# A change to a kernel

A Trainium2 kernel in Tile. Each change is traced through the code before it is run; then its result is given, and at the end why.

## The inputs

From the reference program:

~~~python
D_MODEL = 1024
BATCH = 1
SEQ = 1024
DEPTH = 2
GRID_W = 64
BLOCK_Q = 128
CHUNK = 128
ROPE_THETA = 10000.0
EPS = 1e-6
A_HEADS = 8
A_KV_HEADS = 2
A_HEAD_DIM = 64
A_WIDTH = A_HEADS * A_HEAD_DIM
A_KV_WIDTH = A_KV_HEADS * A_HEAD_DIM
B_GROUPS = 4
B_GROUP_DIM = 128
B_WIDTH = B_GROUPS * B_GROUP_DIM
M_HEADS = 4
M_HEAD_DIM = 128
M_WIDTH = M_HEADS * M_HEAD_DIM
MEM_LEN = 256
N_BRANCH = 3
BRANCH_WIDTH = 512
IN_SPLITS = (A_WIDTH, A_KV_WIDTH, A_KV_WIDTH, A_WIDTH,
             B_WIDTH, B_WIDTH, B_WIDTH,
             M_WIDTH, M_WIDTH,
             N_BRANCH * D_MODEL)
IN_WIDTH = sum(IN_SPLITS)
kernel_name = "hybrid_gqa_gmlp_memory_encoder"
_first_inputs = setup_inputs
_narrow_inputs = setup_inputs
~~~

The reference program's inputs, by name, type and shape:

~~~text
x: float32 [1, 1024, 1024]
mem: float32 [1, 256, 1024]
norm_g: float32 [2, 1024]
w_in: float32 [2, 1024, 6912]
q_norm_g: float32 [2, 64]
k_norm_g: float32 [2, 64]
sg_ln_g: float32 [2, 512]
sg_ln_b: float32 [2, 512]
w_s: float32 [2, 4, 128, 128]
b_s: float32 [2, 4, 128]
mem_norm_g: float32 [2, 1024]
w_mem_kv: float32 [2, 1024, 1024]
w_br: float32 [2, 3, 512, 1024]
w_out: float32 [2, 1024, 1024]
final_g: float32 [1024]
~~~

## The kernel

This version passes the check below.

~~~python
from contextlib import ExitStack
import concourse.bass as bass
import concourse.tile as tile
from concourse import mybir
from concourse.masks import make_identity
from concourse._compat import with_exitstack
F32 = mybir.dt.float32
F32R = mybir.dt.float32r
AF = mybir.ActivationFunctionType
ALU = mybir.AluOpType
AX = mybir.AxisListType
PSUM = bass.MemoryType.PSUM
P = 128
T = 1024
D = 1024
NT = T // P
KT = D // P
DEPTH = 2
EPS = 1e-6
GRID_W = 64
MEM = 256
NB = 3
IN_W = 6912
Q0, K0, V0, ZA0, UB0, VB0, ZB0, QM0, ZM0, G0 = 0, 512, 640, 768, 1280, 1792, 2304, 2816, 3328, 3840
MOVING = {1: "b11", 2: "b21", 3: "b22", 4: "t4", 5: "t1", 6: "t2", 7: "t3"}
PLACE = {1: -1, 6: 1, 2: 2, 7: 4, 5: 5, 4: 7, 3: 10}
EARLY = 4
AHEAD = 7
LEAD = 3
@with_exitstack
def trunk(ctx, tc, x_in, mem, norm_g, w_in, q_norm_g, k_norm_g, sg_ln_g, sg_ln_b, w_s, b_s,
          mem_norm_g, w_mem_kv, w_br, w_out, final_g, rope_t, out):
    nc = tc.nc
    const = ctx.enter_context(tc.tile_pool(name="const", bufs=1))
    slp = ctx.enter_context(tc.tile_pool(name="slp", bufs=15))
    wp = ctx.enter_context(tc.tile_pool(name="wp", bufs=8))
    rawp = ctx.enter_context(tc.tile_pool(name="rawp", bufs=2))
    b2p = ctx.enter_context(tc.tile_pool(name="b2p", bufs=18))
    sm = ctx.enter_context(tc.tile_pool(name="sm", bufs=4))
    dram = ctx.enter_context(tc.tile_pool(name="dram", bufs=1, space=bass.MemoryType.DRAM))
    ps_t = ctx.enter_context(tc.tile_pool(name="ps_t", bufs=2, space=PSUM))
    ps_m = ctx.enter_context(tc.tile_pool(name="ps_m", bufs=1, space=PSUM))
    def slab(shape=(P, 4, 512), dt=F32R):
        return slp.tile(list(shape), dt, name="s8", tag="s8")
    def wt(shape=(P, 4, 256), dt=F32R):
        return wp.tile(list(shape), dt, name="wt", tag="wt")
    def b2(dt=F32, shape=(P, 512)):
        return b2p.tile(list(shape), dt, name="b2", tag="b2")
    wide = [None]
    def psS(dt=F32):
        return wide[0].tile([P, 1024], dt, name="psS", tag="psS")
    def psB(dt=F32):
        return wide[0].tile([P, 512], dt, name="psB", tag="psB")
    scope = [ctx.enter_context(ExitStack())]
    def banks(n):
        scope[0].close()
        wide[0] = scope[0].enter_context(tc.tile_pool(name="ps%d" % n, bufs=n, space=PSUM, reuse_waits="tile"))
    def psT(dt=F32):
        return ps_t.tile([P, 512], dt, name="psT", tag="psT")
    def psM(dt=F32):
        return ps_m.tile([P, 512], dt, name="psM", tag="psM")
    def psA(dt=F32):
        return ps_m.tile([P, 512], dt, name="psA", tag="psA")
    def f32(ap):
        return ap.bitcast(F32)
    def pe(op):
        tc.stamp_issue_order_token(op.ins, "pe")
    def dma(out, in_):
        nc.sync.dma_start(out=out, in_=in_)
    eye = b2()[:, :P]
    make_identity(nc, eye)
    identr = const.tile([P, P], F32R, name="identr")
    nc.vector.tensor_copy(identr, eye)
    ident = f32(identr)
    mhalf = const.tile([P, 8], F32, name="mhalf")
    nc.vector.memset(mhalf, -0.5)
    def dt_(name, shape):
        return dram.tile(list(shape), F32, name=name)
    x_mid = dt_("x_mid", (T, D))
    def mm3(ps, sh, sl, mh, ml, start, stop, skip=False):
        pe(nc.tensor.matmul(ps, sh, mh, start=start, stop=False, skip_group_check=skip))
        pe(nc.tensor.matmul(ps, sh, ml, start=False, stop=False, skip_group_check=skip))
        pe(nc.tensor.matmul(ps, sl, mh, start=False, stop=stop, skip_group_check=skip))
    def turn(out, in_, idn=None):
        pe(nc.tensor.transpose(out, in_, ident if idn is None else idn))
    def split(h, l, src, scale=None, lo=None):
        lo = lo or nc.vector
        if scale is None:
            nc.scalar.copy(h, src)
            lo.tensor_tensor(out=l, in0=src, in1=f32(h), op=ALU.subtract)
        else:
            nc.scalar.activation(h, src, AF.Copy, scale=scale)
            return nc.vector.scalar_tensor_tensor(out=l, in0=src, scalar=scale, in1=f32(h),
                                                  op0=ALU.mult, op1=ALU.subtract)
    def rstd_of(ss, n, width):
        r = sm.tile([P, n], F32, name="rstd", tag="rstd%d" % n)
        with tc.high_priority(offset=300):
            nc.gpsimd.tensor_scalar(out=r, in0=ss, scalar1=1.0 / width, scalar2=EPS, op0=ALU.mult, op1=ALU.add)
            nc.gpsimd.tensor_tensor(out=r, in0=r, in1=mhalf[:, :n], op=ALU.pow)
        return r
    def rms_rows(x, gb, out=None):
        dump = wt((P, D), F32)
        ss = sm.tile([P, 1], F32, name="ss", tag="ss1")
        nc.scalar.activation(dump, x, AF.Square, accum_out=ss)
        r = rstd_of(ss, 1, D)
        nc.vector.scalar_tensor_tensor(out=x if out is None else out, in0=x, scalar=r, in1=gb, op0=ALU.mult, op1=ALU.mult)
    def fetch(src, c0, ncol, nk=KT, k0=0):
        raw = rawp.tile([P, nk, ncol], F32, name="raw", tag="raw")
        dma(raw, src[k0 * P:(k0 + nk) * P, c0:c0 + ncol].rearrange("(k p) n -> p k n", p=P))
        return raw
    def split_w(raw, lo=None):
        w = wt([P, 2] + [int(n) for n in raw.shape[1:]])
        tc.stamp_issue_order_token(nc.scalar.copy(w[:, 0], raw).ins, "cast")
        (lo or nc.gpsimd).tensor_tensor(out=w[:, 1], in0=raw, in1=f32(w[:, 0]), op=ALU.subtract)
        return w[:, 0], w[:, 1]
    kv_d = [dt_("kv_d%d" % l, (4, P, 4, MEM)) for l in range(DEPTH)]
    raw_kv = []
    wanted = [(l, n) for l in range(DEPTH) for n in range(4)]
    def get_kv():
        if wanted:
            l, n = wanted.pop(0)
            raw_kv.append(fetch(w_mem_kv[l], n * 256, 256))
    def memory(l):
        gb = wt((P, D), F32)
        rows = slab((P, 2, D), F32)
        dma(rows[:, 0], mem[0, :P])
        dma(gb, mem_norm_g[l].partition_broadcast(P))
        dma(rows[:, 1], mem[0, P:2 * P])
        yield
        for mt in range(2):
            rms_rows(rows[:, mt], gb)
        mTh, mTl = slab((P, KT, MEM)), slab((P, KT, MEM))
        for mt in range(2):
            for i in range(2):
                pt = psT()
                for j in range(4):
                    turn(pt[:, j * P:(j + 1) * P], rows[:, mt, (4 * i + j) * P:(4 * i + j + 1) * P])
                m = slice(mt * P, (mt + 1) * P)
                k = slice(4 * i, 4 * i + 4)
                split(mTh[:, k, m], mTl[:, k, m], pt.rearrange("p (k t) -> p k t", k=4))
        yield
        for n in range(4):
            raw = raw_kv.pop(0)
            get_kv()
            W = [split_w(raw[:, i:i + 2], nc.vector if i % 4 else nc.gpsimd) for i in range(0, KT, 2)]
            for j in range(2):
                ps = psB()[:, :256]
                c = slice(j * P, (j + 1) * P)
                for kt in range(KT):
                    wh, wl = W[kt // 2]
                    if n < 2:
                        mm3(ps, wh[:, kt % 2, c], wl[:, kt % 2, c], mTh[:, kt], mTl[:, kt], kt == 0, kt == KT - 1)
                    else:
                        mm3(ps, mTh[:, kt, c], mTl[:, kt, c], wh[:, kt % 2], wl[:, kt % 2], kt == 0, kt == KT - 1)
                s = b2(F32R, (P, 2, 256))
                split(s[:, 0], s[:, 1], ps)
                if n < 2:
                    dma(kv_d[l][2 * n + j, :, :2].rearrange("p a m -> p a m"), f32(s))
                else:
                    for h in range(2):
                        dma(kv_d[l][2 * (n - 2) + h, :, 2:, c], f32(s[:, :, h * P:(h + 1) * P]))
            yield
    class Tokens:
        def __init__(self):
            self.ops = {}
            self.later = []
        def get(self, name):
            if name not in self.ops:
                self.ops[name] = slab(), slab()
            return self.ops[name]
        def rest(self):
            return [z[2] for z in sorted(self.later, key=lambda z: (("t3", "t1", "t4").index(z[0]), z[1]))]
        def put(self, y, tt):
            c = slice((tt % 4) * P, (tt % 4 + 1) * P)
            pts = []
            for i in range(2):
                pt = psT()
                for j in range(4):
                    turn(pt[:, j * P:(j + 1) * P], y[:, (4 * i + j) * P:(4 * i + j + 1) * P])
                pts.append(pt.rearrange("p (k t) -> p k t", k=4))
            if tt < 4:
                for i, name in enumerate(("b11", "b21")):
                    h, l = self.get(name)
                    split(h[:, :, c], l[:, :, c], pts[i])
                return
            four = (P, 4, P)
            tensor = nc.vector.tensor_tensor
            b12 = b2(F32, four)
            nc.scalar.copy(b12, pts[0])
            h, l = self.get("b22")
            split(h[:, :, c], l[:, :, c], pts[1])
            t1, t2, t3, t4 = (b2(F32, four) for _ in range(4))
            b11, b21 = (tuple(f32(z)[:, :, c] for z in self.get(n)) for n in ("b11", "b21"))
            tensor(out=t3, in0=pts[1], in1=b12, op=ALU.subtract)
            tensor(out=t1, in0=b12, in1=b11[0], op=ALU.subtract)
            tensor(out=t1, in0=t1, in1=b11[1], op=ALU.subtract)
            tensor(out=t2, in0=pts[1], in1=t1, op=ALU.subtract)
            h, l = self.get("t2")
            split(h[:, :, c], l[:, :, c], t2, lo=nc.vector)
            tensor(out=t4, in0=b21[0], in1=t2, op=ALU.subtract)
            tensor(out=t4, in0=t4, in1=b21[1], op=ALU.add)
            def part(name, t):
                def step():
                    h, l = self.get(name)
                    split(h[:, :, c], l[:, :, c], t, lo=nc.gpsimd if name == "t4" else nc.vector)
                self.later.append((name, tt, step))
            for name, t in (("t3", t3), ("t1", t1), ("t4", t4)):
                part(name, t)
    def combos(quad):
        a11, a12, a21, a22 = (quad(j, k) for j in range(2) for k in range(2))
        tensor = nc.vector.tensor_tensor
        def part():
            return b2(F32, (P, 4, P))
        def rest():
            s1, s2 = part(), part()
            tensor(out=s1, in0=a21, in1=a22, op=ALU.add)
            tensor(out=s2, in0=s1, in1=a11, op=ALU.subtract)
            yield 6, split_w(s2)
            s3 = part()
            tensor(out=s3, in0=a11, in1=a21, op=ALU.subtract)
            yield 7, split_w(s3)
            s4 = part()
            tensor(out=s4, in0=a12, in1=s2, op=ALU.subtract)
            yield 5, split_w(s1)
            yield 4, split_w(a22)
            yield 3, split_w(s4)
        return a11, a12, rest()
    zbank = [0]
    class Block:
        def __init__(self, use):
            self.use = use
        def product(self, p, w, h):
            def mm(ps, start):
                for k in range(4):
                    mm3(ps, w[0][:, k], w[1][:, k], h[0][:, k], h[1][:, k], start and k == 0, k == 3, skip=True)
            def add(ps, t, o):
                with tc.high_priority(offset=400):
                    nc.vector.tensor_tensor(out=o, in0=ps, in1=t, op=ALU.add)
            if p == 1:
                self.X = psB()
                mm(self.X, True)
                self.c1 = b2()
                with tc.high_priority(offset=400):
                    nc.scalar.copy(self.c1, self.X)
            elif p == 6:
                self.Y = psB()
                mm(self.Y, True)
                self.u2 = b2()
                add(self.Y, self.c1, self.u2)
            elif p == 2:
                mm(self.X, False)
                self.use(0, 0, self.X, True)
            elif p == 7:
                mm(self.Y, False)
                self.u3 = b2()
                add(self.Y, self.c1, self.u3)
            elif p == 5:
                zbank[0] = 1 - zbank[0]
                self.Z = psM() if zbank[0] else psA()
                mm(self.Z, True)
                add(self.Z, self.u3, self.u3)
                self.use(1, 1, self.u3, False)
            elif p == 4:
                mm(self.Y, False)
                add(self.Y, self.c1, self.c1)
                self.use(1, 0, self.c1, False)
            else:
                mm(self.Z, False)
                add(self.Z, self.u2, self.u2)
                self.use(0, 1, self.u2, False)
    def half(th):
        return slice(th * 512, (th + 1) * 512)
    class Layer:
        def __init__(self, l):
            def d(name, *shape):
                return dt_(f"{name}{l}", shape)
            self.l = l
            self.proj = d("proj_d", 10, P, T)
            self.uz = d("uz_d", 4, P, T)
            self.za = d("za_d", 4, P, T)
            self.zm = d("zm_d", 4, P, T)
            self.qm = d("qm_d", 4, P, 2, T)
            self.g = d("g_d", 3 * KT, P, T)
            self.yb = d("yb_d", 4, P, 2, T)
            self.k = d("k_d", 2, P, 2, T)
            self.v = d("v_d", P, 2, NT, P)
            self.qs = d("qs_d", 2, NT, P, 512)
    def blocks(L):
        def silu2(z):
            t = b2()
            nc.scalar.activation(t, z, AF.Tanh, scale=0.5)
            nc.vector.scalar_tensor_tensor(out=t, in0=t, scalar=1.0, in1=z, op0=ALU.add, op1=ALU.mult)
            return t
        def keep(dst):
            def use(j, th, z, bank):
                if bank:
                    t = b2()
                    nc.scalar.copy(t, z)
                    z = t
                dma(dst[j][:, half(th)], z)
            return use
        def gate(dst):
            def use(j, th, z, bank):
                dma(dst[j][:, half(th)], silu2(z))
            return use
        def both(dst):
            got = {}
            def use(j, th, z, bank):
                got[j, th] = z
                if (0, th) in got and (1, th) in got:
                    a = silu2(got[1, th])
                    u = got[0, th]
                    (nc.gpsimd if th else nc.vector).tensor_tensor(out=a, in0=a, in1=u, op=ALU.mult)
                    dma(dst[:, half(th)], a)
            return use
        def parts(dst):
            def use(j, th, z, bank):
                h, lo = b2(F32R), b2(F32R)
                split(h, lo, z, lo=nc.vector if bank else nc.gpsimd)
                dma(dst[j][:, 0, half(th)], f32(h))
                dma(dst[j][:, 1, half(th)], f32(lo))
            return use
        def logit(dst):
            def use(j, th, z, bank):
                t = b2() if bank else z
                nc.scalar.activation(t, z, AF.Tanh, scale=0.5)
                dma(dst[j][:, half(th)], t)
            return use
        out = [(K0, V0, keep(L.proj[4:6]))]
        out += [(Q0 + i * 256, Q0 + i * 256 + P, keep(L.proj[2 * i:2 * i + 2])) for i in range(2)]
        out += [(UB0 + f * P, ZB0 + f * P, both(L.uz[f])) for f in range(4)]
        out += [(VB0 + i * 256, VB0 + i * 256 + P, keep(L.proj[6 + 2 * i:8 + 2 * i])) for i in range(2)]
        out += [(ZA0 + i * 256, ZA0 + i * 256 + P, gate(L.za[2 * i:2 * i + 2])) for i in range(2)]
        out += [(QM0 + i * 256, QM0 + i * 256 + P, parts(L.qm[2 * i:2 * i + 2])) for i in range(2)]
        out += [(ZM0 + i * 256, ZM0 + i * 256 + P, gate(L.zm[2 * i:2 * i + 2])) for i in range(2)]
        out += [(G0 + i * 256, G0 + i * 256 + P, logit(L.g[2 * i:2 * i + 2])) for i in range(12)]
        return out
    def in_proj(L, H, between, side, closing):
        todo = blocks(L)
        n = len(todo)
        seq = [(b + j, p) for b in range(0, EARLY, 2) for p in (1, 2) for j in range(2)]
        seq += [(b + j, p) for b in range(0, EARLY, 2) for p in (6, 7, 5, 4, 3) for j in range(2)]
        seq += sorted(((b, p) for b in range(EARLY, n) for p in PLACE), key=lambda z: 7 * z[0] + PLACE[z[1]])
        state = [Block(use) for _, _, use in todo]
        src = w_in[L.l]
        loads = [(todo[b][0], todo[b + 1][0]) for b in range(0, EARLY, 2)] + [z[:2] for z in todo]
        raws, rests, ops = [], {}, {}
        def get_raw():
            if loads:
                cols = loads.pop(0)
                raw = rawp.tile([P, KT, 2, P], F32, name="raw", tag="raw")
                if cols[1] == cols[0] + P:
                    dma(raw.rearrange("p k j n -> p k (j n)"), src[:, cols[0]:cols[0] + 2 * P].rearrange("(k p) n -> p k n", p=P))
                else:
                    for j, c in enumerate(cols):
                        dma(raw[:, :, j], src[:, c:c + P].rearrange("(k p) n -> p k n", p=P))
                raws.append(raw)
        def quad(raw):
            return lambda j, k: raw[:, 4 * k:4 * k + 4, j]
        def operand(b, p):
            if b < EARLY and p < 3:
                o = split_w(quad(raws[0])(b % 2, p - 1), nc.vector if p == 2 else nc.gpsimd)
                if b % 2 and p == 2:
                    raws.pop(0)
                    get_raw()
                return o
            if b not in rests:
                rests[b] = combos(quad(raws.pop(0)))
            if p < 3:
                return split_w(rests[b][p - 1])
            q, o = next(rests[b][2])
            assert q == p
            if p == 4:
                get_raw()
            return o
        get_raw()
        get_raw()
        made = 0
        running = []
        for i, (b, p) in enumerate(seq):
            while made < min(i + 1 + AHEAD, len(seq)):
                ops[seq[made]] = operand(*seq[made])
                made += 1
            state[b].product(p, ops.pop((b, p)), H.get(MOVING[p]))
            between(i)
            while side and side[0][0] <= i:
                running.append([i, side.pop(0)[1]])
            if i == len(seq) - 8:
                closing()
            for r in [r for r in running if r[0] <= i][:2]:
                m = next(r[1], None)
                if m is None:
                    running.remove(r)
                else:
                    r[0] = i + m
        assert not running and not side
    class Rope:
        def __init__(self, v, tab, nh, tt, out, sq):
            self.v, self.nh, self.out, self.sq = v, nh, out, sq
            self.cos, self.sin = tab[:, 0, tt], tab[:, 1, tt]
        def heads(self, t):
            return t.rearrange("p (h d) -> p h d", h=self.nh)
        def begin(self):
            nc.scalar.activation(self.sq, self.v, AF.Square)
            nc.vector.tensor_tensor(out=self.heads(self.out), in0=self.heads(self.v),
                                    in1=self.cos.unsqueeze(1).broadcast_to([P, self.nh, 64]), op=ALU.mult)
        def turn(self):
            nh = self.nh
            ss = sm.tile([P, nh], F32, name="ssq", tag="ssq%d" % nh)
            nc.vector.tensor_reduce(out=ss, in_=self.heads(self.sq), axis=AX.X, op=ALU.add)
            self.r = rstd_of(ss, nh, 64)
            v5 = self.v.rearrange("p (h a s f) -> p h a s f", h=nh, a=2, s=2)
            o5 = self.sq.rearrange("p (h a s f) -> p h a s f", h=nh, a=2, s=2)
            s5 = self.sin.rearrange("p (a s f) -> p a s f", a=2, s=2)
            for s in range(2):
                nc.vector.tensor_tensor(out=o5[:, :, :, s], in0=v5[:, :, :, 1 - s],
                                        in1=s5[:, :, s].unsqueeze(1).broadcast_to([P, nh, 2, 16]), op=ALU.mult)
            nc.vector.tensor_tensor(out=self.out, in0=self.out, in1=self.sq, op=ALU.add)
        def end(self):
            t3 = self.heads(self.out)
            nc.vector.tensor_tensor(out=t3, in0=t3, in1=self.r.unsqueeze(2).broadcast_to([P, self.nh, 64]), op=ALU.mult)
            return t3
    def rope_table(tab, gb, cs, scale):
        nc.vector.scalar_tensor_tensor(out=tab[:, 0], in0=cs[:, 0], scalar=scale, in1=gb.unsqueeze(1).broadcast_to([P, NT, 64]),
                                       op0=ALU.mult, op1=ALU.mult)
        g5 = gb.rearrange("p (a s f) -> p a s f", a=2, s=2)
        c5 = cs[:, 1].rearrange("p t (a s f) -> p t a s f", a=2, s=2)
        o5 = tab[:, 1].rearrange("p t (a s f) -> p t a s f", a=2, s=2)
        for a in range(2):
            for s in range(2):
                nc.vector.scalar_tensor_tensor(out=o5[:, :, a, s], in0=c5[:, :, a, s], scalar=scale,
                                               in1=g5[:, a, 1 - s].unsqueeze(1).broadcast_to([P, NT, 16]), op0=ALU.mult, op1=ALU.mult)
    tabs = [None]
    def tables(l):
        cs = wt((P, 2, NT, 64), F32)
        dma(cs, rope_t)
        t = b2()
        gains = [t[:, i * 64:(i + 1) * 64] for i in range(2)]
        dma(gains[0], k_norm_g[l].partition_broadcast(P))
        dma(gains[1], q_norm_g[l].partition_broadcast(P))
        yield 2
        tab = slab((P, 2, 2, NT, 64), F32)
        rope_table(tab[:, 0], gains[0], cs, 1.0)
        rope_table(tab[:, 1], gains[1], cs, 0.125)
        tabs[0] = tab[:, 0], tab[:, 1]
    def qkv(L, tt):
        t = slice(tt * P, (tt + 1) * P)
        qt, kt = b2(F32, (P, 4, P)), b2(F32, (P, 2, P))
        dma(qt, L.proj[0:4, :, t].rearrange("f p t -> p f t"))
        dma(kt, L.proj[4:6, :, t].rearrange("f p t -> p f t"))
        yield 4
        pt = psT()
        for f in range(2):
            turn(pt[:, f * P:(f + 1) * P], kt[:, f])
        kr = b2()
        nc.scalar.copy(kr[:, :256], pt[:, :256])
        pt = psT()
        for f in range(4):
            turn(pt[:, f * P:(f + 1) * P], qt[:, f])
        qr = b2()
        nc.scalar.copy(qr, pt)
        yield 1
        v = kr[:, P:2 * P].rearrange("p (g d) -> p g d", g=2)
        vs = b2(F32R, (P, 2, 2, 64))
        nc.scalar.copy(vs[:, :, 0], v)
        tabk, tabq = tabs[0]
        tmp = b2()
        k = Rope(kr[:, :P], tabk, 2, tt, tmp[:, :P], tmp[:, P:2 * P])
        q = Rope(qr, tabq, 8, tt, b2(), b2())
        k.begin()
        q.begin()
        yield 1
        nc.vector.tensor_tensor(out=vs[:, :, 1], in0=v, in1=f32(vs[:, :, 0]), op=ALU.subtract)
        dma(L.v[:, :, tt], f32(vs).rearrange("p g s d -> p g (s d)"))
        q.turn()
        k.turn()
        yield 1
        q, k = q.end(), k.end()
        yield 1
        ks = b2(F32R, (P, 2, 2, 2, 64))
        for s in range(2):
            nc.scalar.copy(ks[:, :, 0, s], k)
        qs = [b2(F32R, (P, 4, 2, 64)) for _ in range(2)]
        for g in range(2):
            nc.scalar.copy(qs[g][:, :, 0], q[:, 4 * g:4 * g + 4])
        yield 1
        for s in range(2):
            nc.vector.tensor_tensor(out=ks[:, :, 1, s], in0=k, in1=f32(ks[:, :, 0, s]), op=ALU.subtract)
        for g in range(2):
            nc.vector.tensor_tensor(out=qs[g][:, :, 1], in0=q[:, 4 * g:4 * g + 4], in1=f32(qs[g][:, :, 0]), op=ALU.subtract)
        yield 1
        pt = psT(F32R)
        for g in range(2):
            for i in range(2):
                turn(pt[:, (2 * g + i) * P:(2 * g + i + 1) * P], ks[:, g, i].rearrange("p s d -> p (s d)"), identr)
        o = b2(F32R)
        nc.scalar.copy(o, f32(pt))
        for g in range(2):
            dma(L.k[g, :, :, t], f32(o[:, g * 256:(g + 1) * 256]).rearrange("p (i t) -> p i t", i=2))
        yield 1
        for g in range(2):
            pt = psT(F32R)
            for h in range(4):
                turn(pt[:, h * P:(h + 1) * P], qs[g][:, h].rearrange("p s d -> p (s d)"), identr)
            o = b2(F32R)
            nc.scalar.copy(o, f32(pt))
            dma(L.qs[g, tt], f32(o))
    spat = [None]
    def spatial_consts(l):
        c = slab((P, 2048), F32)
        gbb = c[:, :1024].rearrange("p (i n) -> p i n", i=2)
        dma(gbb[:, 0], sg_ln_g[l].partition_broadcast(P))
        dma(gbb[:, 1], sg_ln_b[l].partition_broadcast(P))
        w = b2(F32, (P, 4, P))
        dma(w, w_s[l].rearrange("g p q -> p g q"))
        bs = b2(F32, (P, 4, P))
        dma(bs, b_s[l].partition_broadcast(P))
        yield 2
        pt = psT()
        for g in range(4):
            turn(pt[:, g * P:(g + 1) * P], w[:, g])
        wsT = wt((P, 4, 2, P))
        split(wsT[:, :, 0], wsT[:, :, 1], pt.rearrange("p (g q) -> p g q", g=4))
        spat[0] = gbb, wsT, bs
    def spatial(L, tt):
        t = slice(tt * P, (tt + 1) * P)
        vt, uz = b2(F32, (P, 4, P)), b2(F32, (P, 4, P))
        dma(vt, L.proj[6:10, :, t].rearrange("f p t -> p f t"))
        dma(uz, L.uz[:, :, t].rearrange("f p t -> p f t"))
        yield 4
        gbb, wsT, bs = spat[0]
        v = psT()
        for f in range(4):
            turn(v[:, f * P:(f + 1) * P], vt[:, f])
        st = sm.tile([P, 6], F32, name="st", tag="st")
        nc.vector.bn_stats(st, v)
        mv = sm.tile([P, 2], F32, name="mv", tag="mv")
        nc.vector.bn_aggr(mv, st)
        vn = b2()
        nc.vector.tensor_scalar(out=vn, in0=v, scalar1=mv[:, 0:1], scalar2=None, op0=ALU.subtract)
        r = rstd_of(mv[:, 1:2], 1, 1)
        yield 1
        nc.vector.scalar_tensor_tensor(out=vn, in0=vn, scalar=r, in1=gbb[:, 0], op0=ALU.mult, op1=ALU.mult)
        nc.vector.tensor_tensor(out=vn, in0=vn, in1=gbb[:, 1], op=ALU.add)
        yield 1
        vh, vl = b2(F32R), b2(F32R)
        nc.scalar.copy(vh, vn)
        yield 1
        nc.vector.tensor_tensor(out=vl, in0=vn, in1=f32(vh), op=ALU.subtract)
        yield 1
        m = b2(F32, (P, 4, P))
        for j in range(2):
            mx = psT()
            for g in range(2):
                c = slice((2 * j + g) * P, (2 * j + g + 1) * P)
                o = mx[:, g * 256:(g + 1) * 256]
                pe(nc.tensor.matmul(o, vh[:, c], wsT[:, 2 * j + g], start=True, stop=False))
                pe(nc.tensor.matmul(o[:, :P], vl[:, c], wsT[:, 2 * j + g, 0], start=False, stop=True))
            mx = mx.rearrange("p (g s q) -> p g s q", g=2, s=2)
            mj = m[:, 2 * j:2 * j + 2]
            nc.vector.tensor_tensor(out=mj, in0=mx[:, :, 1], in1=bs[:, 2 * j:2 * j + 2], op=ALU.add)
            nc.vector.tensor_tensor(out=mj, in0=mx[:, :, 0], in1=mj, op=ALU.add)
        nc.vector.tensor_tensor(out=m, in0=m, in1=uz, op=ALU.mult)
        yield 1
        y = b2(F32R, (P, 4, P)), b2(F32R, (P, 4, P))
        nc.scalar.activation(y[0], m, AF.Copy, scale=0.5)
        yield 1
        nc.vector.scalar_tensor_tensor(out=y[1], in0=m, scalar=0.5, in1=f32(y[0]), op0=ALU.mult, op1=ALU.subtract)
        for i in range(2):
            dma(L.yb[:, :, i, t].rearrange("f p t -> p f t"), f32(y[i]))
    def branch(L, n, y, merged, bank=psM, done=lambda d, th: None):
        first = n == 1
        closed = []
        raws = [fetch(w_br[L.l, n], 0, 512, 4)]
        W = {}
        def pieces(d0):
            if d0 < KT and d0 not in W:
                for j in range(2):
                    W[d0 + j] = split_w(raws[d0 // 4][:, :, (d0 % 4 + j) * P:(d0 % 4 + j + 1) * P])
        pieces(0)
        yield
        raws.append(fetch(w_br[L.l, n], 512, 512, 4))
        order = [(d0, th) for d0 in range(0, KT, 2) for th in range(2)]
        if not first:
            order.sort(key=lambda z: z[1])
        for d0, th in order:
            if th or not first:
                pieces(d0 + 2)
            for d in (d0, d0 + 1):
                wh, wl = W[d]
                t = b2()
                dma(t, L.g[n * KT + d][:, half(th)])
                up = bank()
                for kt in range(4):
                    mm3(up, wh[:, kt], wl[:, kt], y[th][0][:, kt], y[th][1][:, kt], kt == 0, kt == 3)
                    if kt < 3:
                        yield
                if first and len(merged) == d0 // 2:
                    merged.append(slab((P, 2, T), F32))
                m = merged[d0 // 2][:, d % 2, half(th)]
                o = m if first else t
                with tc.high_priority(offset=200):
                    op = nc.vector.scalar_tensor_tensor(out=o, in0=t, scalar=1.0, in1=up, op0=ALU.add, op1=ALU.mult)
                if n == 0:
                    tc.stamp_issue_order_token(op.ins, "merge")
                if not first:
                    nc.gpsimd.tensor_tensor(out=m, in0=m, in1=t, op=ALU.add)
                closed.append((d, th))
                if len(closed) > 2:
                    done(*closed.pop(0))
                yield
        for z in closed:
            done(*z)
    def cross(L, after):
        kv = []
        def heads(i):
            s = slab((P, 2, 4, MEM))
            dma(f32(s), kv_d[L.l][2 * i:2 * i + 2].rearrange("h p a m -> p h a m"))
            kv.extend((s[:, 0], s[:, 1]))
        sc = P ** -0.5
        units = [(h, th) for th in range(2) for h in range(4)]
        y = []
        ps = {}
        def load(h, th):
            q = b2(F32R), b2(F32R)
            for i in range(2):
                dma(f32(q[i]), L.qm[h][:, i, half(th)])
            return q
        def scores(i, qh, ql):
            h, th = units[i]
            S = psS()
            for i0 in range(2):
                pair = [(slice(j * P, (j + 1) * P), S[:, j * MEM:(j + 1) * MEM]) for j in (i0, i0 + 2)]
                for t, o in pair:
                    pe(nc.tensor.matmul(o, qh[:, t], kv[h][:, 0], start=True, stop=False))
                    pe(nc.tensor.matmul(o, qh[:, t], kv[h][:, 1], start=False, stop=False))
                for t, o in pair:
                    pe(nc.tensor.matmul(o, ql[:, t], kv[h][:, 0], start=False, stop=True))
            nm = sm.tile([P, 4], F32, name="nm4", tag="nm4")
            nc.vector.tensor_reduce(out=nm, in_=S.rearrange("p (i m) -> p i m", i=4), axis=AX.X, op=ALU.max, negate=True)
            nc.vector.tensor_scalar(out=nm, in0=nm, scalar1=sc, scalar2=None, op0=ALU.mult)
            p = ps[i] = wt((P, T), F32)
            sums = sm.tile([P, 4], F32, name="sums4", tag="sums4")
            for j in range(4):
                o = slice(j * MEM, (j + 1) * MEM)
                nc.scalar.activation(p[:, o], S[:, o], AF.Exp, bias=nm[:, j:j + 1], scale=sc, accum_out=sums[:, j:j + 1])
            nc.vector.reciprocal(sums, sums)
            for j in range(4):
                o = slice(j * MEM, (j + 1) * MEM)
                nc.gpsimd.tensor_scalar(out=p[:, o], in0=p[:, o], scalar1=sums[:, j:j + 1], scalar2=1.0, op0=ALU.mult, op1=ALU.mult)
        def turned(i):
            p = ps.pop(i)
            parts = []
            for mt in range(2):
                pt = psT()
                for j in range(4):
                    turn(pt[:, j * P:(j + 1) * P], p[:, j * MEM + mt * P:j * MEM + (mt + 1) * P])
                parts.append((b2(F32R), b2(F32R)))
                split(*parts[mt], pt)
            return parts
        def values(i, parts):
            h, th = units[i]
            z = b2()
            dma(z, L.zm[h][:, half(th)])
            acc = psA()
            for mt in range(2):
                m = slice(mt * P, (mt + 1) * P)
                mm3(acc, kv[h][:, 2, m], kv[h][:, 3, m], *parts[mt], mt == 0, mt == 1)
            if len(y) == th:
                y.append((slab(), slab()))
            nc.vector.tensor_tensor(out=z, in0=acc, in1=z, op=ALU.mult)
            split(y[th][0][:, h], y[th][1][:, h], z, 0.5)
        def more(n):
            for _ in range(n):
                next(fill, None)
        q = load(*units[0])
        heads(0)
        fill = yield
        heads(1)
        for i in range(len(units) + 1):
            if i < len(units):
                scores(i, *q)
                if i + 1 < len(units):
                    q = load(*units[i + 1])
            more(4)
            if i:
                parts = turned(i - 1)
                more(4)
                values(i - 1, parts)
            if i == len(units) - 1:
                after(y)
        for _ in fill:
            pass
        yield
    def attention(L, fill, after):
        kS = []
        V = None
        def keys(g):
            s = slab((P, 2, T))
            dma(f32(s), L.k[g])
            kS.append(s)
        keys(0)
        qSs = {}
        def query(g, tt):
            q = b2(F32R, (P, 4, P))
            dma(f32(q), L.qs[g, tt].rearrange("p (h t) -> p h t", h=4))
            qSs[g, tt] = q
        query(0, 0)
        V = slab((P, 2, NT, P))
        dma(f32(V), L.v)
        units = [(g, tt, pr) for g in range(2) for tt in range(NT) for pr in range(2)]
        n = len(units)
        pp, chunks, accs, o, y = {}, {}, {}, {}, {}
        def scores(k, hh):
            g, tt, pr = units[k]
            qS = qSs[g, tt]
            h = 2 * pr + hh
            S = psS()
            for b in range(2):
                s = half(b)
                pe(nc.tensor.matmul(S[:, s], qS[:, h], kS[g][:, 0, s], start=True, stop=False))
                pe(nc.tensor.matmul(S[:, s], qS[:, h], kS[g][:, 1, s], start=False, stop=True))
            nm = sm.tile([P, 1], F32, name="nm", tag="nm")
            nc.vector.tensor_reduce(out=nm, in_=S, axis=AX.X, op=ALU.max, negate=True)
            if hh == 0:
                pp[k] = slab((P, 2, T), F32)
            p = pp[k][:, hh]
            sums = sm.tile([P, 1], F32, name="sums", tag="sums")
            nc.scalar.activation(p, S, AF.Exp, bias=nm, accum_out=sums)
            nc.vector.reciprocal(sums, sums)
            nc.gpsimd.tensor_scalar(out=p, in0=p, scalar1=sums, scalar2=1.0, op0=ALU.mult, op1=ALU.mult)
        def turned(G):
            k, c = divmod(G, 4)
            pt = psT()
            for j in range(2):
                for h in range(2):
                    kt = 2 * c + j
                    turn(pt[:, (2 * j + h) * P:(2 * j + h + 1) * P], pp[k][:, h, kt * P:(kt + 1) * P])
            chunks[G] = b2(F32R), b2(F32R)
            with tc.high_priority(offset=100):
                split(*chunks[G], pt)
        def weigh(G):
            k, c = divmod(G, 4)
            g, tt, pr = units[k]
            if c == 0:
                accs[k] = psA()
            acc = accs[k]
            for i, pv in enumerate(chunks.pop(G)):
                for j in range(2):
                    pe(nc.tensor.matmul(acc[:, :256], V[:, g, 2 * c + j], pv[:, j * 256:(j + 1) * 256],
                                        start=c + i + j == 0, stop=c == 3 and i + j == 2))
            if c < 3:
                return
            if g not in o:
                o[g] = slab((P, 2, T), F32)
            b = b2()
            both, tmp = b[:, :256], b[:, 256:256 + P]
            nc.scalar.copy(both, acc[:, :256])
            t = slice(tt * P, (tt + 1) * P)
            ob = o[g][:, pr]
            nc.scalar.copy(tmp[:64], both[64:, :P])
            nc.scalar.copy(tmp[64:], both[:64, P:])
            nc.gpsimd.tensor_tensor(out=ob[:64, t], in0=both[:64, :P], in1=tmp[:64], op=ALU.add)
            nc.gpsimd.tensor_tensor(out=ob[64:, t], in0=both[64:, P:], in1=tmp[64:], op=ALU.add)
        def finish(f, th):
            s = half(th)
            sz = b2()
            dma(sz, L.za[f][:, s])
            if th not in y:
                y[th] = slab(), slab()
            of = o[f // 2][:, f % 2, s]
            nc.vector.tensor_tensor(out=of, in0=of, in1=sz, op=ALU.mult)
            split(y[th][0][:, f], y[th][1][:, f], of, 0.5)
        for i in range(1, 3):
            query(*units[2 * i][:2])
        yield
        todo = [(k, hh) for k in range(n) for hh in range(2)]
        for i in range(5):
            scores(*todo.pop(0))
            next(fill, None)
        for G in range(LEAD):
            turned(G)
        for G in range(4 * n):
            k, c = divmod(G, 4)
            weigh(G)
            if G + LEAD < 4 * n:
                turned(G + LEAD)
            if todo and c % 2 == 0:
                scores(*todo.pop(0))
            if k % 2 == 0 and c == 0 and k + 6 < n:
                query(*units[k + 6][:2])
            if G == 24:
                keys(1)
            if G == 4 * n - 12:
                after(y)
            if G in FINISH:
                finish(*FINISH[G])
            if G * 9 // 16 < (G + 1) * 9 // 16:
                next(fill, None)
        for _ in fill:
            pass
        for f, th in FINISH_LAST:
            finish(f, th)
    def out_proj(L, mT, x_src, half_done, done, after, resident):
        xt = {}
        def load(c):
            W = []
            for k0 in (0, 4):
                raw = fetch(w_out[L.l], c * 512, 512, 4, k0)
                W += [split_w(raw[:, i], nc.vector if i % 2 else nc.gpsimd) for i in range(4)]
            return W
        def rows(i):
            return slice(2 * i * P, (2 * i + 2) * P)
        def pair(i, cs=slice(0, D)):
            xt[i] = slab((P, 2, D), F32)
            dma(xt[i][:, :, cs], x_src[rows(i), cs].rearrange("(i p) d -> p i d", p=P))
        def products(op, tt, W, kts):
            t = slice((tt % 4) * P, (tt % 4 + 1) * P)
            for kt in kts:
                h, l = mT[tt // 4][kt // 4]
                wh, wl = W[kt]
                mm3(op, h[:, kt % 4, t], l[:, kt % 4, t], wh, wl, kt == 0, kt == KT - 1)
        def add(op, x):
            nc.vector.tensor_tensor(out=x, in0=op, in1=x, op=ALU.add)
        W = load(0)
        for th in range(2):
            if resident:
                pair(2 * th)
                pair(2 * th + 1)
            xs = []
            for i in range(4):
                tt = 4 * th + i
                if resident:
                    xs.append(xt[tt // 2][:, tt % 2, :512])
                else:
                    xs.append(b2())
                    dma(xs[i], x_src[tt * P:(tt + 1) * P, :512])
            ops = [psM(), psA(), psB(), psB()] if th else [psB() for _ in range(4)]
            steps = [(kt, i) for kt in range(KT) for i in range(4)]
            if th:
                steps.sort(key=lambda z: z[1])
            for kt, i in steps:
                products(ops[i], 4 * th + i, W, [kt])
                if kt == KT - 1:
                    tt = 4 * th + i
                    add(ops[i], xs[i])
                    half_done(tt, xs[i])
                    if not resident:
                        dma(x_mid[tt * P:(tt + 1) * P, :512], xs[i])
        W = load(1)
        for tt in range(NT):
            if not resident and tt % 2 == 0:
                pair(tt // 2, slice(512, D))
                dma(xt[tt // 2][:, :, :512], x_mid[rows(tt // 2), :512].rearrange("(i p) d -> p i d", p=P))
            op = psB()
            products(op, tt, W, range(KT))
            x = xt[tt // 2][:, tt % 2]
            add(op, x[:, 512:])
            done(tt, x)
            after(tt)
    banks(4)
    H = Tokens()
    gb = wt((P, D), F32)
    x0 = {}
    def take_x(i):
        s = slab((P, 2, D), F32)
        dma(s, x_in[0, 2 * i * P:(2 * i + 2) * P].rearrange("(i p) d -> p i d", p=P))
        x0[2 * i], x0[2 * i + 1] = s[:, 0], s[:, 1]
    def norm_x(tt):
        rms_rows(x0[tt], gb)
    def second_half(H, put):
        done = []
        def between(i):
            if i in (0, 2):
                put(NT - 2 + i // 2)
            for step in [z for z in H.rest() if z not in done][:2 if i > 2 else 0]:
                done.append(step)
                step()
        return between
    def put_x(tt):
        H.put(x0.pop(tt), tt)
    mems = [memory(0), memory(1)]
    next(mems[0])
    get_kv()
    take_x(0)
    dma(gb, norm_g[0].partition_broadcast(P))
    get_kv()
    take_x(1)
    next(mems[0])
    next(mems[0])
    next(mems[1])
    norm_x(0)
    next(mems[0])
    put_x(0)
    norm_x(1)
    take_x(2)
    next(mems[0])
    put_x(1)
    norm_x(2)
    take_x(3)
    next(mems[1])
    next(mems[0])
    put_x(2)
    norm_x(3)
    next(mems[1])
    put_x(3)
    norm_x(4)
    norm_x(5)
    next(mems[1])
    norm_x(6)
    next(mems[1])
    put_x(4)
    norm_x(7)
    next(mems[1])
    put_x(5)
    between = second_half(H, put_x)
    for l in range(DEPTH):
        L = Layer(l)
        side = [(4, tables(l))]
        side += [(27 + 9 * tt, qkv(L, tt)) for tt in range(NT)]
        side += [(95, spatial_consts(l))]
        side += [(103 + 9 * tt, spatial(L, tt)) for tt in range(NT)]
        xatt = cross(L, lambda y: start_m(y))
        in_proj(L, H, between, side, lambda: next(xatt))
        merged = []
        banks(2)
        yb = []
        for th in range(2):
            s = slab(), slab()
            for i in range(2):
                dma(f32(s[i]), L.yb[:, :, i, half(th)].rearrange("f p t -> p f t"))
            yb.append(s)
        later = []
        def start(*g):
            later.extend(g)
            for x in g:
                next(x)
        b_fill = branch(L, 1, yb, merged)
        next(b_fill)
        def start_m(y):
            m = branch(L, 2, y, merged)
            start(m, attention(L, m, lambda y: start(branch(L, 0, y, merged, psB, turned))))
        mT = [[None, None], [None, None]]
        def turned(d, th):
            if mT[th][d // 4] is None:
                mT[th][d // 4] = slab(), slab()
            h, l = mT[th][d // 4]
            tc.stamp_issue_order_token(split(h[:, d % 4], l[:, d % 4], merged[d // 2][:, d % 2, half(th)], 0.5).ins, "merge")
        xatt.send(b_fill)
        for _ in later.pop():
            pass
        banks(4)
        for _ in later.pop():
            pass
        part = []
        def square(x, name, bufs=None):
            ss = sm.tile([P, 1], F32, name=name, tag=name, bufs=bufs or 4)
            nc.scalar.activation(b2(), x, AF.Square, accum_out=ss)
            return ss
        def first_half(tt, x):
            ss = square(x, "ssp", NT)
            nc.gpsimd.tensor_scalar(out=ss, in0=ss, scalar1=1.0 / D, scalar2=EPS, op0=ALU.mult, op1=ALU.add)
            part.append(ss)
        def rstd(tt, x):
            r = sm.tile([P, 1], F32, name="rstd", tag="rstd1")
            ss = square(x[:, 512:], "ss1")
            with tc.high_priority(offset=300):
                nc.gpsimd.tensor_scalar(out=r, in0=ss, scalar1=1.0 / D, scalar2=part[tt], op0=ALU.mult, op1=ALU.add)
                nc.gpsimd.tensor_tensor(out=r, in0=r, in1=mhalf[:, :1], op=ALU.pow)
            return r
        gb = slab((P, D), F32)
        if l + 1 < DEPTH:
            dma(gb, norm_g[l + 1].partition_broadcast(P))
            H = Tokens()
            rows = {}
            def done(tt, x):
                dma(x_mid[tt * P:(tt + 1) * P, 512:], x[:, 512:])
                r = rstd(tt, x)
                nc.vector.scalar_tensor_tensor(out=x, in0=x, scalar=r, in1=gb, op0=ALU.mult, op1=ALU.mult)
                rows[tt] = x
            def after(tt):
                if tt > 1:
                    H.put(rows.pop(tt - 2), tt - 2)
            out_proj(L, mT, x_in[0], first_half, done, after, False)
            between = second_half(H, lambda tt: H.put(rows.pop(tt), tt))
        else:
            dma(gb, final_g.partition_broadcast(P))
            def half_done(tt, x):
                first_half(tt, x)
                nc.gpsimd.tensor_tensor(out=x, in0=x, in1=gb[:, :512], op=ALU.mult)
            def done(tt, x):
                r = rstd(tt, x)
                nc.scalar.activation(x[:, :512], x[:, :512], AF.Copy, scale=r)
                nc.vector.scalar_tensor_tensor(out=x[:, 512:], in0=x[:, 512:], scalar=r, in1=gb[:, 512:], op0=ALU.mult, op1=ALU.mult)
                for c in range(2):
                    cs = slice(c * 512, (c + 1) * 512)
                    dma(out[0, tt * P:(tt + 1) * P, cs], x[:, cs])
            out_proj(L, mT, x_mid, half_done, done, lambda tt: None, True)
FINISH = {110: (0, 0), 112: (1, 0), 115: (0, 1), 118: (1, 1), 121: (2, 0), 124: (3, 0)}
FINISH_LAST = ((2, 1), (3, 1))
_INS = ['x', 'mem', 'norm_g', 'w_in', 'q_norm_g', 'k_norm_g', 'sg_ln_g', 'sg_ln_b', 'w_s', 'b_s',
        'mem_norm_g', 'w_mem_kv', 'w_br', 'w_out', 'final_g']
def _rope_tables():
    import numpy as np
    t = np.arange(T)
    inv = (np.float32(10000.0) ** (-np.arange(16, dtype=np.float32) / np.float32(16))).astype(np.float32)
    ang = np.stack([(t // GRID_W).astype(np.float32)[:, None] * inv, (t % GRID_W).astype(np.float32)[:, None] * inv], 1)
    c, s = np.cos(ang), np.sin(ang)
    cos = np.stack([c, c], 2).reshape(T, 64).astype(np.float32)
    sin = np.stack([-s, s], 2).reshape(T, 64).astype(np.float32)
    return np.ascontiguousarray(np.stack([cos, sin]).reshape(2, NT, P, 64).transpose(2, 0, 1, 3))
def kernel(**inputs):
    import numpy as _np
    import concourse.bacc as _bacc
    import concourse.tile as _tile
    from concourse import mybir as _mybir
    from concourse.bass_utils import run_bass_kernel_spmd as _run
    nc = _bacc.Bacc("TRN2", target_bir_lowering=False, num_devices=1)
    arrays, args = {}, []
    given = {n: _np.ascontiguousarray(inputs[n]) for n in _INS}
    given["rope"] = _rope_tables()
    for name, a in given.items():
        arrays[f"in_{name}_dram"] = a
        args.append(nc.dram_tensor(f"in_{name}_dram", a.shape, _mybir.dt.from_np(a.dtype), kind="ExternalInput").ap())
    args.append(nc.dram_tensor("out_0_dram", (1, T, D), F32, kind="ExternalOutput").ap())
    with _tile.TileContext(nc) as tc:
        trunk(tc, *args)
    r = _run(nc, [arrays], core_ids=[0])
    return r.results[0]["out_0_dram"]
~~~

## The check

Each version is built for the chip and then run in the instruction-level simulator with its race detector on. The run must end, and the outputs must be finite and agree with the reference within bounds. A version can fail by a data race, a semaphore race, a deadlock, NaN or inf, wrong values, a read of memory that it has not written, or a refusal by the build. The simulator fills memory that was never written with NaN and refuses most reads of bytes that still belong to an earlier tile. Tile gives a tile its slot at its first write; tiles of one tag take their slots in the order in which the code first writes them, while other ready work may be reordered; a deadlock over slots is found when the kernel is built. The race detector takes semaphore waits and drains, with what follows from them, as order. Queue order serves between TensorE's matmuls and transposes, except in the row-tile case below; on another engine it does not order a compute instruction's write after an earlier compute instruction's read, whatever the distance. It also counts as data races, when nothing orders them, two engines on one PSUM bank and 32-partition quadrant, reads included; two matmuls from different row tiles of one tiling mode into one bank and quadrant; and two Pool instructions in which different Q7 cores both read or both write the same 16 partitions, the cores being counted from each operand's start partition. A wait on an engine's compute instruction covers its earlier compute instructions. Most reads of SBUF or PSUM bytes last written under another tensor's name are refused, padding included.

## Change 1, to the kernel above

~~~diff
--- before.py
+++ after.py
@@ -24,7 +24,7 @@
 Q0, K0, V0, ZA0, UB0, VB0, ZB0, QM0, ZM0, G0 = 0, 512, 640, 768, 1280, 1792, 2304, 2816, 3328, 3840
 MOVING = {1: "b11", 2: "b21", 3: "b22", 4: "t4", 5: "t1", 6: "t2", 7: "t3"}
 PLACE = {1: -1, 6: 1, 2: 2, 7: 4, 5: 5, 4: 7, 3: 10}
-EARLY = 4
+EARLY = 6
 AHEAD = 7
 LEAD = 3
 @with_exitstack
~~~

### Trace

1. The diff has one hunk, one constant: `EARLY = 4` becomes `EARLY = 6`. It is read only in `in_proj`: twice in `seq`, in the `sorted` tail, in `loads`, and in `operand`. Through these it moves the `rawp` loads, the `wt` operands, the `psB`, `psM` and `psA` banks, and the `b2` tiles. The `side` indices 4, 27, 95 and 103 stay.

2. New sequence. `for b in range(0, EARLY, 2)` gives b = 0, 2, 4. Products 1 and 2 fill i = 0..11: (0,1),(1,1),(0,2),(1,2), then pairs 2/3 and 4/5. Products 6,7,5,4,3 of pair 0/1 take i = 12..21, pair 2/3 takes 22..31, pair 4/5 takes 32..41. Before, these phases were 0..7, 8..17 and 18..27.

3. Do raw loads still match their users? `loads` starts with three two-column pairs, then blocks 0, 1, 2 and onward. Two are fetched at the start. Popping pair 0 fetches pair 4, popping pair 2 fetches block 0, popping pair 4 fetches block 1. `raws.pop(0)` for (0,6) and (1,6) then yields blocks 0 and 1, and each `p == 4` fetches the next. Block 6 arrives at block 4's product 4, before (6,1). At most two raws are live against `bufs=2`. The indexing holds.

4. Are moving operands ready? `second_half` runs two of the 12 deferred steps per trip from i = 3, so they finish by i = 8. The first product 7 is now at i = 14. This is looser than before.

5. How long does each X bank live? `self.X = psB()` at product 1, last matmul at product 2, then `self.use(0, 0, self.X, True)`. For `keep`, the bank is copied at once by `nc.scalar.copy(t, z)`, so blocks 0 to 2 (K/V and two Q blocks) free X after product 2. Blocks 3 to 6 use `both`, which only stores it: `got[j, th] = z`. X is read by `in1=u` when (1,0) arrives, in product 4 of that same block. So X3, X4 and X5 stay live until product 4 of blocks 3, 4 and 5, at i = 29, 39 and 40.

6. Count of `psB` under `banks(4)`, four slots. Old order: X0..X3, then Y0, Y1 with only X3 held, so three; then Y2, Y3 with X3, again three. New order: X0, X1, X2 free after product 2; X3, X4, X5 remain after i = 11. At i = 12, `self.Y = psB()` for block 0 takes the fourth slot. At i = 13, block 1 needs Y1, a fifth.

7. Could Y0 free its slot first? Its last writes are products 7 and 4 of block 0, at i = 14 and 18. Each matmul goes through `pe(...)`, which stamps the issue-order token "pe", so (0,7) follows (1,6) on TensorE. (1,6) cannot write Y1 without a slot. Y0 is not released.

8. Could X3, X4 or X5 free first? X3 needs the `both` use at (1,0), fed by `add(self.Y, self.c1, self.c1)` of block 3. Y3 comes after Y1 in `psB` order and in "pe" order. X4 and X5 are later still. All four slots wait on work behind Y1: a closed cycle. PSUM cannot supply more, since two `psT`, one `psM`, one `psA` and four `psB` banks make the eight that the Trainium skill gives per partition (PSUM page).

9. The Z banks are no added issue: `zbank` alternates psM and psA for the pair, each released at product 3 before the next pair's product 5.

10. Is `qkv(L, 0)` at i = 27 still after its producers? It reads `L.proj[0:4, :, t]`. `proj[3]` comes from block 2, j = 1; its first half is stored by `self.use(1, 0, ...)` at product 4, now i = 28. Formerly all of block 2 was stored by i = 26. So in layer 0 the load at i = 27 precedes the write and would fetch bytes never written. This is a second fault, visible only when the program runs.

11. Ranking: the `psB` cycle follows from fixed tag order plus stamped TensorE order, so no schedule escapes it, and slot deadlocks are found at build. The early read of `proj[3]` is equally certain but belongs to simulation, which is later. The forecast is a deadlock over `psB` at Y1 in layer 0.

Verdict before the run: it deadlocks (chance of passing: 2 in 100).

### Result

The version deadlocked.

~~~text
DeadlockException: Deadlock detected!
Tile s8_3609 (needed by I-3610, InstDMACopy from kernel.py::69) is waiting for a slot of tag 's8' (without tag= or offset=, a tile's tag is its name) of pool 'slp' (bufs=15); all of that tag's slots are held by s8_1125, s8_1126, s8_1182, s8_1183, s8_1214, s8_1242, s8_1243, s8_321, s8_322, s8_325, s8_326, s8_837, s8_838, s8_849, s8_850.
Tile psB_1350 (needed by I-1351, InstMatmult from kernel.py::81) is waiting for a slot of tag 'psB' (without tag= or offset=, a tile's tag is its name) of pool 'ps4' (bufs=4); all of that tag's slots are held by psB_1167, psB_1253, psB_1277, psB_1332.
Tile wt_1365 (needed by I-1366, InstTensorCopy from kernel.py::113) is waiting for a slot of tag 'wt' (without tag= or offset=, a tile's tag is its name) of pool 'wp' (bufs=8); all of that tag's slots are held by wt_1192, wt_1227, wt_1250, wt_1274, wt_1294, wt_1309, wt_1326, wt_1347.
Tile raw_1505 (needed by I-1506, InstDMACopy from kernel.py::69) is waiting for a slot of tag 'raw' (without tag= or offset=, a tile's tag is its name) of pool 'rawp' (bufs=2); all of that tag's slots are held by raw_1312, raw_1329.
If the tiles on a line above must be live at the same time, raise bufs= for their tag or give some of them another tag.
  line 1026, in kernel: with _tile.TileContext(nc) as tc:
~~~

## Trying a fix

Steps 5 to 8 found it: `psB_1350` is Y1, and holders `psB_1167`, `psB_1253`, `psB_1277`, `psB_1332` fit X3, X4, X5, Y0. `both` must free its bank at product 2. Step 10's early `qkv` load needs starts four indices later, with the later side work shifted alike.

~~~diff
--- before.py
+++ after.py
@@ -307,4 +307,8 @@
             got = {}
             def use(j, th, z, bank):
+                if bank:
+                    t = b2()
+                    nc.scalar.copy(t, z)
+                    z = t
                 got[j, th] = z
                 if (0, th) in got and (1, th) in got:
@@ -918,7 +922,7 @@
         L = Layer(l)
         side = [(4, tables(l))]
-        side += [(27 + 9 * tt, qkv(L, tt)) for tt in range(NT)]
-        side += [(95, spatial_consts(l))]
-        side += [(103 + 9 * tt, spatial(L, tt)) for tt in range(NT)]
+        side += [(31 + 9 * tt, qkv(L, tt)) for tt in range(NT)]
+        side += [(99, spatial_consts(l))]
+        side += [(107 + 9 * tt, spatial(L, tt)) for tt in range(NT)]
         xatt = cross(L, lambda y: start_m(y))
         in_proj(L, H, between, side, lambda: next(xatt))
~~~

Every X bank is now copied out after product 2, so Y0 and Y1 find slots. `qkv(L, 0)` loads at i = 31, after block 2's last store at i = 30. The last `spatial` ends near i = 180 of 189. The new risk is tag `b2`: six `c1`, three copies, two `u2`, `u3` and four weight sums make about 17 of 18 at i = 16; near i = 36, with `qkv`, about 16. Chance of passing: 80 in 100.

The patched version passed the check.

The passing run confirms that both changes together suffice, in the simulator and not on a chip; neither was tested alone. The patch cures the fault and keeps `EARLY = 6`, at the cost of extra `b2` tiles and ScalarE copies. "Every X bank is now copied out" is false: `gate`, `parts` and `logit` read theirs directly at product 2, and none of them keeps the bank for a later product. Step 10's load needs one index, not "four indices later": i = 28 stores its half before side work runs.

## Why change 1 failed

The rule is a count of slots under fixed first-write order, with TensorE held in the stamped "pe" order: a bank that a callback only remembers for a read at a later product still holds its slot until that read. `banks(4)` and `got[j, th] = z` set both sides of that count. Before the change only block 3's X lay beside two Y banks. A second rule is that a side load must follow the product that stores its bytes, and with `EARLY = 4` block 2 stored the first half of `proj[3]` at i = 24, before the load at i = 27.

On a chip. The build stops while the instructions are being ordered, so no program exists and nothing reaches a chip.

The trace in hindsight. Steps 5 to 8 decided it.

Step 5 is false in "at i = 29, 39 and 40": pair 4/5 begins at i = 32, so its product 4 falls at 38 and 39. The cycle is unaffected.

Step 10's second fault stands in the code, though no run showed it: `qkv(L, 0)` loads `proj[3]` at i = 27, while block 2 first stores that half at i = 28. It applies to both layers, since each `Layer` names its own `proj_d`. The patched version lacks it, since the load moves to i = 31.

To carry over. When a change lets more blocks start before the first finishes, count the slots of each shared tag held at every later allocation, including tiles a callback merely remembers until a later product. Recheck fixed trip indices that load what those blocks store.
